# A change to a kernel

A Trainium2 kernel in Tile for eight cores. Each change is traced through the code before it is run; then its result is given, and at the end why.

## The inputs

From the reference program:

~~~python
D_MODEL = 1024
BATCH = 1
SEQ = 256
DEPTH = 1
HEAD_DIM = 64
HEADS_DIFF = 4
HEADS_MOBA = 8
N_HEADS_TOTAL = HEADS_DIFF + HEADS_MOBA
DIFF_WIDTH = HEADS_DIFF * 2 * HEAD_DIM
MOBA_WIDTH = HEADS_MOBA * HEAD_DIM
MIX_WIDTH = DIFF_WIDTH + MOBA_WIDTH
IN_PROJ_WIDTH = 3 * MIX_WIDTH
DIFF_Q_BLOCK = 128
MOBA_BLOCK = 256
MOBA_TOPK = 3
MOBA_Q_CHUNK = 16
NUM_BUCKETS = 32
MAX_DISTANCE = 2048
N_GROUPS = 4
EXPERTS_PER_GROUP = 8
N_EXPERTS = N_GROUPS * EXPERTS_PER_GROUP
EXPERTS_PER_TOKEN = 2
EXPERT_HIDDEN = 256
DISPATCH_CHUNK = 256
RMS_EPS = 1e-6
NEG_INF = -1e30
kernel_name = 'hybrid_diffattn_moba_hier_moe'
_drawn_inputs = setup_float32
def setup_float32(seed: int = 0) -> dict:
    key = jax.random.key(0)
    ks = jax.random.split(key, 20)
    f32 = jnp.float32
    def nrm(k, shape, scale):
        return jax.random.normal(k, shape, f32) * scale
    def gain(k, shape):
        return 1.0 + 0.05 * jax.random.normal(k, shape, f32)
    return {
        'x': nrm(ks[0], (BATCH, SEQ, D_MODEL), 1.0),
        'norm1_g': gain(ks[1], (DEPTH, D_MODEL)),
        'w_in': nrm(ks[2], (DEPTH, D_MODEL, IN_PROJ_WIDTH), D_MODEL ** -0.5),
        'diff_q_g': gain(ks[3], (DEPTH, HEAD_DIM)),
        'diff_k_g': gain(ks[4], (DEPTH, HEAD_DIM)),
        'lambda_q1': nrm(ks[5], (DEPTH, HEAD_DIM), 0.1),
        'lambda_k1': nrm(ks[6], (DEPTH, HEAD_DIM), 0.1),
        'lambda_q2': nrm(ks[7], (DEPTH, HEAD_DIM), 0.1),
        'lambda_k2': nrm(ks[8], (DEPTH, HEAD_DIM), 0.1),
        'diff_sub_g': gain(ks[9], (DEPTH, 2 * HEAD_DIM)),
        'moba_q_g': gain(ks[10], (DEPTH, HEAD_DIM)),
        'moba_k_g': gain(ks[11], (DEPTH, HEAD_DIM)),
        'rel_bias': nrm(ks[12], (NUM_BUCKETS, N_HEADS_TOTAL), 0.5),
        'w_out': nrm(ks[13], (DEPTH, MIX_WIDTH, D_MODEL), MIX_WIDTH ** -0.5),
        'norm2_g': gain(ks[14], (DEPTH, D_MODEL)),
        'router_group': nrm(ks[15], (DEPTH, D_MODEL, N_GROUPS), D_MODEL ** -0.5),
        'router_expert': nrm(ks[16], (DEPTH, N_GROUPS, D_MODEL, EXPERTS_PER_GROUP), D_MODEL ** -0.5),
        'w_gate': nrm(ks[17], (DEPTH, N_EXPERTS, D_MODEL, EXPERT_HIDDEN), D_MODEL ** -0.5),
        'w_up': nrm(ks[18], (DEPTH, N_EXPERTS, D_MODEL, EXPERT_HIDDEN), D_MODEL ** -0.5),
        'w_down': nrm(ks[19], (DEPTH, N_EXPERTS, EXPERT_HIDDEN, D_MODEL), EXPERT_HIDDEN ** -0.5),
    }
def setup_float32(seed=0):
    import zlib
    import numpy as np
    out = dict(_drawn_inputs(seed))
    spreads = {}
    factors = {'lambda_q1': 8.0, 'moba_q_g': 3.675, 'moba_k_g': 3.434}
    for name, (base, spread) in spreads.items():
        noise = np.random.default_rng([zlib.crc32(name.encode()), seed]).standard_normal(out[name].shape)
        drawn = base * np.exp(spread * noise) if base else spread * noise
        out[name] = __import__('jax').numpy.asarray(drawn.astype(out[name].dtype))
    for name, factor in factors.items():
        out[name] = (out[name] * factor).astype(out[name].dtype)
    return out
def setup_inputs():
    return {k: jnp.asarray(v).astype(jnp.bfloat16) for k, v in setup_float32(0).items()}
~~~

## The kernel

This version passes the check below.

~~~python
import contextlib
import math
import numpy as np
from concourse import bass, mybir
from concourse.masks import make_identity
F32 = mybir.dt.float32
F16 = mybir.dt.float16
BF16 = mybir.dt.bfloat16
ACT = mybir.ActivationFunctionType
ALU = mybir.AluOpType
AX = mybir.AxisListType
N_CORES = 8
TOK = 256
D = 1024
KT = 8
SLOTS = 32
CAP = 32
EPL = 4
EPS = 1e-6
NEG = -1e30
LAMBDA_INIT = 0.8 - 0.6 * math.exp(0.0)
ALL = ("core_a", "core_b", "hbm")
def input_shard_spec():
    return {
        "w_in": (None, None, "core_a"),
        "w_gate": (None, ALL, None, None),
        "w_up": (None, ALL, None, None),
        "w_down": (None, ALL, None, None),
    }
def _t5_bucket(n):
    n = np.maximum(n, 0)
    nf = np.maximum(n, 1).astype(np.float32)
    large = 16 + (np.log(nf / np.float32(16)) / np.float32(math.log(2048 / 16)) * np.float32(16)).astype(np.int32)
    return np.where(n < 16, n, np.minimum(large, 31))
def _bucket_onehot():
    b = np.zeros((33, 384), np.float16)
    dist = 255 - np.arange(384)
    bk = _t5_bucket(dist)
    for j in range(32):
        b[j] = (bk == j) & (dist >= 0)
    b[32] = dist < 0
    return b
P_ISD, P_NISD, P_EXPO, P_ISD8, P_NISD8, P_END = 0, 1, 2, 3, 4, 5
def _core_table():
    t = np.zeros((N_CORES, 128, P_END), np.float32)
    for c in range(N_CORES):
        isd = 1.0 if c < 4 else 0.0
        t[c, :, P_ISD] = isd
        t[c, :, P_NISD] = 1.0 - isd
        t[c, :, P_EXPO] = -0.5 * isd
        t[c, :, P_ISD8] = 0.125 * isd
        t[c, :, P_NISD8] = 0.125 * (1.0 - isd)
    return t.reshape(N_CORES * 128, P_END)
def kernel(tc, ins, outs):
    nc = tc.nc
    out = outs[0]
    group = [list(range(N_CORES))]
    x, w_in, w_out = ins["x"], ins["w_in"], ins["w_out"]
    oh33_d = nc.inline_tensor(_bucket_onehot(), name="const_oh")
    core_d = nc.inline_tensor(_core_table(), name="core_table")
    with (
        tc.sbuf_pool(name="sb", bufs=1) as sb,
        tc.psum_pool(name="pj", bufs=1) as pj,
        tc.psum_pool(name="ps", bufs=7) as ps,
        tc.manual_schedule(),
        contextlib.ExitStack() as stack,
    ):
        T2 = range(2)
        def one(name, shape=(128, 512), dt=F32):
            return ps.tile(list(shape), dt, name=name, tag="b")
        def mm(o, l, r, first, last=True):
            nc.tensor.matmul(o, l, r, start=first, stop=last, skip_group_check=True)
        idt = sb.tile([128, 128], F16, name="idt")
        blkt = sb.tile([128, 128], F16, name="blkt")
        trit = sb.tile([128, 128], F16, name="trit")
        jmt = sb.tile([128, 128], F16, name="jmt")
        iot = sb.tile([128, SLOTS], F16, name="iot")
        oh33 = sb.tile([33, 384], F16, name="oh33")
        ctab = sb.tile([128, P_END], F32, name="ctab")
        xt = sb.tile([128, 2, D], BF16, name="xt")
        win = sb.tile([128, 3, KT, 128], BF16, name="win")
        rb = sb.tile([33, 12], BF16, name="rb")
        g1 = sb.tile([128, 8], BF16, name="g1")
        g2 = sb.tile([128, 8], BF16, name="g2")
        gq4 = sb.tile([128, 4], BF16, name="gq4")
        subg = sb.tile([128, 1], BF16, name="subg")
        lamt = sb.tile([1, 4, 64], BF16, name="lamt")
        g2r = sb.tile([8, 128], BF16, name="g2r")
        g2f = sb.tile([128, 8], F32, name="g2f")
        rtE = sb.tile([128, 4, 64], BF16, name="rtE")
        rtG = sb.tile([128, 8, 4], BF16, name="rtG")
        wout = sb.tile([128, KT, 128], BF16, name="wout")
        wor = sb.tile([128, D], BF16, name="wor")
        dz = sb.tile([128, 512], BF16, name="dz")
        nc.vector.memset(dz[:], 0.0)
        extra = sb.tile([128, 2, D], BF16, name="extra")
        nc.vector.memset(extra[:], 0.0)
        identb = sb.tile([128, 128], BF16, name="identb")[:]
        lam_names = ["lambda_q1", "lambda_q2", "lambda_k1", "lambda_k2"]
        gq_names = ["diff_q_g", "diff_k_g", "moba_q_g", "moba_k_g"]
        wv = w_in[0].rearrange("(p k) (s c) -> s p k c", p=128, s=3)
        nc.sync.dma_start(out=xt[:, 0], in_=x[0, 0:128, :])
        pid_a = nc.scalar.partition_id()
        nc.sync.dma_start(out=g1[:], in_=ins["norm1_g"][0].rearrange("(p k) -> p k", k=8))
        nc.sync.dma_start(out=xt[:, 1], in_=x[0, 128:256, :])
        nc.gpsimd.memset(rb[:], NEG)
        nc.sync.dma_start(out=oh33[:], in_=oh33_d[:, :])
        nc.gpsimd.dma_start(out=rb[0:32, :], in_=ins["rel_bias"][:, :])
        make_identity(nc, identb)
        off_a = (pid_a % 4) * 128
        nc.scalar.dma_start(out=win[:, 0], in_=wv[0][:, :, bass.ds(off_a, 128)])
        nc.scalar.preload_act_table_set("natural_log_exp_and_others")
        pid_s = nc.sync.partition_id()
        off_s = (pid_s % 4) * 128
        my_cols = bass.ds(pid_s * 128, 128)
        nc.sync.dma_start(out=win[:, 1], in_=wv[1][:, :, bass.ds(off_s, 128)])
        nc.sync.dma_start(out=ctab[:], in_=core_d[my_cols, :])
        nc.sync.dma_start(out=win[:, 2], in_=wv[2][:, :, bass.ds(off_s, 128)])
        pid_v = nc.vector.partition_id()
        for i in range(4):
            nc.gpsimd.dma_start(out=gq4[:, i:i + 1], in_=bass.AP(tensor=ins[gq_names[i]], offset=0, ap=[[0, 2], [1, 64], [1, 1]]))
        for i in range(4):
            nc.gpsimd.dma_start(out=lamt[:, i], in_=ins[lam_names[i]][0:1, :])
        nc.gpsimd.dma_start(out=subg[:], in_=ins["diff_sub_g"][0].rearrange("(p o) -> p o", o=1))
        nc.gpsimd.dma_start(out=g2[:], in_=ins["norm2_g"][0].rearrange("(p k) -> p k", k=8))
        nc.gpsimd.memset(jmt[:], 0.0)
        nc.gpsimd.affine_select(out=jmt[:], in_=jmt[:], compare_op=ALU.not_equal, fill=1.0, base=-127, pattern=[[1, 128]], channel_multiplier=1)
        pid_g = nc.gpsimd.partition_id()
        ya_y = [sb.tile([128, 8, 128], F16, name=f"yall{t}") for t in T2]
        wpa = sb.tile([128, 8, 36], F16, name="wpa")
        ssa = [sb.tile([128, 8, 1], F32, name=f"ssa{t}") for t in T2]
        x1a = [sb.tile([128, 8, 128], F16, name=f"x1a{t}") for t in T2]
        ya0 = sb.tile([128, 8, 2, 64], BF16, name="ya0")
        fa0 = sb.tile([128, 2, 8, 64], BF16, name="fa0")
        ya = [sb.tile([128, 8, 64], BF16, name=f"ya1{t}") for t in T2]
        fa = [sb.tile([128, 8, 64], BF16, name=f"fa1{t}") for t in T2]
        bufs = [b[:] for b in [wout, wpa, ya0, fa0] + ssa + ya_y + x1a + ya + fa]
        cc = stack.enter_context(tc.collective(replica_groups=group, shared_outs=bufs, sems=14))
        sems = list(cc.sems)
        def gather_to(dst, src):
            s = sems.pop()
            cc.remote_dma_broadcast_einops(dst, src, remote_sem=s, repeat="R p f -> S p R f")
            return s, dst
        def scatter_to(dst, src):
            s = sems.pop()
            cc.remote_dma_broadcast_einops(dst, src, remote_sem=s, rearrange="R p S c -> S p R c")
            return s, dst
        def arrive(h):
            cc.wait_inc(h[0], 16, acquire=[h[1]])
        junkp = pj.tile([128, 512], F32, name="junkp", tag="j")
        lamp = junkp[:, 448:450]
        def warm(n, cols=448):
            for _ in range(n):
                nc.tensor.matmul(junkp[:, 0:cols], dz[:, 0:128], dz[:, 0:cols], start=True, stop=True)
        ones = sb.tile([128, 128], F16, name="ones")
        nc.vector.memset(ones[:], 1.0)
        qz = sb.tile([128, 2, TOK], F16, name="qz")
        nc.vector.memset(qz[:], 0.0)
        ve = sb.tile([128, 2, 2, 129], F16, name="ve")
        nc.vector.memset(ve[:, :, :, 128:129], 1.0)
        onef = sb.tile([1, 128], F32, name="onef")
        nc.vector.memset(onef[:], 1.0)
        eps = sb.tile([128, 1], F32, name="eps")
        nc.vector.memset(eps[:], EPS)
        eps128 = sb.tile([128, 1], F32, name="eps128")
        nc.vector.memset(eps128[:], 128 * EPS)
        nc.vector.memset(blkt[:], 0.0)
        for i in T2:
            nc.vector.memset(blkt[64 * i:64 * i + 64, 64 * i:64 * i + 64], 1.0 / 64)
        nc.vector.tensor_copy(idt[:], identb)
        ident, blk = idt[:], blkt[:]
        tri, jmat, iota = trit[:], jmt[:], iot[:]
        warm(5)
        xv = xt[:].rearrange("p t (c k) -> p t k c", k=8)
        hT = sb.tile([128, KT, TOK], F16, name="hT")
        xT = sb.tile([128, 2, KT, 128], BF16, name="xT")
        ss1 = sb.tile([128, 2], F32, name="ss1")
        junk = sb.tile([128, D], F32, name="junk")
        g1f = sb.tile([128, 8], F32, name="g1f")
        rb16 = sb.tile([33, 16], BF16, name="rb16")
        rb2 = sb.tile([33, 2], BF16, name="rb2")
        urow = sb.tile([2, 384], BF16, name="urow")
        bias = sb.tile([128, 2, 256], BF16, name="bias")
        tpd = [one(f"tpd{t}", (128, 5, 128), BF16) for t in T2]
        tpa = [one(f"tpa{t}", (128, 3, 128), BF16) for t in T2]
        def x_transposes(t):
            for k in range(5):
                nc.tensor.transpose(tpd[t][:, k], xv[:, t, k], identb)
            for k in range(3):
                nc.tensor.transpose(tpa[t][:, k], xv[:, t, 5 + k], identb)
        def x_gain(t):
            ts = slice(t * 128, (t + 1) * 128)
            nc.vector.tensor_tensor(hT[:, 0:5, ts], tpd[t][:], g1f[:, 0:5].unsqueeze(2).to_broadcast([128, 5, 128]), ALU.mult)
            for k in range(3):
                nc.scalar.activation(hT[:, 5 + k, ts], tpa[t][:, k], ACT.Copy, scale=g1f[:, 5 + k:6 + k])
        nc.scalar.activation(junk[:], xt[:, 0], ACT.Square, accum_out=ss1[:, 0:1])
        nc.vector.tensor_copy(g1f[:], g1[:])
        x_transposes(0)
        x_gain(0)
        nc.vector.tensor_copy(rb16[:, 0:8].rearrange("p (h j) -> p h j", j=2), rb[:, 0:4].unsqueeze(2).to_broadcast([33, 4, 2]))
        nc.vector.tensor_copy(rb16[:, 8:16], rb[:, 4:12])
        nc.vector.tensor_copy(rb2[:], rb16[:, bass.ds(pid_v * 2, 2)])
        x_transposes(1)
        x_gain(1)
        up = one("up", (2, 384))
        nc.tensor.matmul(up[:], rb2[:], oh33[:], start=True, stop=True)
        nc.scalar.activation(urow[:], up[:], ACT.Copy)
        junkd = sb.tile([128, D], F32, name="junkd")
        nc.vector.scalar_tensor_tensor(junkd[:], xt[:, 1], 1.0, xt[:, 1], ALU.mult, ALU.mult, accum_out=ss1[:, 1:2])
        for j in T2:
            row = urow[j:j + 1, :]
            windows = bass.AP(tensor=row.tensor, offset=row.offset, ap=[list(row.ap[0]), [1, 128], [1, 256]])
            nc.sync.dma_start(out=bias[:, j], in_=windows)
        nc.sync.dma_start(out=wor[:], in_=w_out[0, my_cols, :])
        nc.sync.dma_start(out=rtE[:].rearrange("p g (k e) -> p g k e", k=8), in_=ins["router_expert"][0].rearrange("g (p k) e -> p g k e", k=8))
        nc.sync.dma_start(out=rtG[:], in_=ins["router_group"][0].rearrange("(p k) g -> p k g", k=8))
        nc.sync.dma_start(out=g2r[:].rearrange("k (j c) -> k j c", j=2), in_=ins["norm2_g"][0].rearrange("(j k c) -> k j c", j=2, k=8))
        wgu, wd = [], []
        for e in range(EPL):
            wgu.append(sb.tile([128, KT, 2, 256], BF16, name=f"wgu{e}"))
            wd.append(sb.tile([128, 2, D], BF16, name=f"wd{e}"))
        pieces = []
        for e in range(EPL):
            for wi, nm in enumerate(("w_gate", "w_up")):
                for j in range(2):
                    src = ins[nm][0, e, j * 512:(j + 1) * 512, :].rearrange("(k c) f -> c k f", k=8)
                    pieces.append((wgu[e][64 * j:64 * j + 64, :, wi], src))
        for n in range(2):
            for e in range(EPL):
                src = ins["w_down"][0, e].rearrange("(m p) c -> p m c", p=128)
                w = 256 if (n, e) == (1, EPL - 1) else 512
                for c in range(n * 512, n * 512 + 512, w):
                    pieces.append((wd[e][:, :, c:c + w], src[:, :, c:c + w]))
        issued = []
        def load_pieces(n, after=None):
            for _ in range(n):
                o_, i_ = pieces[len(issued)]
                d = nc.sync.dma_start(out=o_, in_=i_)
                behind = [issued[-4]] if len(issued) >= 4 else []
                for b in behind + ([after] if after is not None else []):
                    tc.add_manual_dep(d.ins, b.ins.name, mybir.DependencyInfo(mybir.DependencyClass.Sync, mybir.DependencyReason.DATA), reason="pace weight loads")
                issued.append(d)
        load_pieces(9)
        vmask = sb.tile([128, 2, 128], F32, name="vmask")
        lprod = sb.tile([1, 2, 64], F32, name="lprod")
        lsum = sb.tile([1, 2], F32, name="lsum")
        lexp = sb.tile([128, 2], F32, name="lexp")
        nlam = sb.tile([128, 3], F32, name="nlam")
        lr1 = sb.tile([128, 2], F32, name="lr1")
        rs1 = sb.tile([128, 2], F32, name="rs1")
        ub = sb.tile([128, 2], BF16, name="ub")
        gm1 = sb.tile([128, 1], F32, name="gm1")
        gm2 = sb.tile([128, 1], F32, name="gm2")
        gqk = sb.tile([128, 1], F32, name="gqk")
        ygain = sb.tile([128, 1], F32, name="ygain")
        sq = sb.tile([128, 2, TOK], BF16, name="sq")
        rsq = sb.tile([128, 2, TOK], F32, name="rsq")
        kn = sb.tile([128, TOK], F16, name="kn")
        rg = sb.tile([128, KT, 36], F16, name="rg")
        nc.vector.tensor_scalar(ub[:], ss1[:], EPS / D, EPS * EPS, ALU.mult, ALU.add)
        for t in T2:
            nc.vector.tensor_copy(xT[:, t, 0:5], tpd[t][:])
        for t in T2:
            nc.vector.tensor_copy(xT[:, t, 5:8], tpa[t][:])
        qp = one("qp", (128, TOK))
        for k in range(KT):
            nc.tensor.matmul(qp[:], win[:, 0, k], hT[:, k], start=(k == 0), stop=(k == KT - 1))
        nc.scalar.activation(sq[:, 0], qp[:], ACT.Square)
        kp = one("kp", (128, TOK))
        for k in range(6):
            nc.tensor.matmul(kp[:], win[:, 1, k], hT[:, k], start=(k == 0), stop=False)
        msq = one("msq", (128, TOK))
        for t in T2:
            mm(msq[:, t * 128:(t + 1) * 128], ub[:, t:t + 1].to_broadcast([128, 128]), ident, t == 0)
        mm(msq[:], blk, sq[:, 0], False)
        for k in range(6, KT):
            nc.tensor.matmul(kp[:], win[:, 1, k], hT[:, k], start=False, stop=(k == KT - 1))
        nc.scalar.activation(rsq[:, 0], msq[:], ACT.Ln)
        nc.scalar.activation(rsq[:, 0], rsq[:, 0], ACT.Exp, scale=-0.5)
        nc.vector.tensor_tensor(gm1[:], gq4[:, 0:1], gq4[:, 1:2], ALU.mult)
        nc.vector.tensor_tensor(gm2[:], gq4[:, 2:3], gq4[:, 3:4], ALU.mult)
        nc.vector.tensor_scalar(gm1[:], gm1[:], ctab[:, P_ISD8:P_ISD8 + 1], None, ALU.mult)
        nc.vector.scalar_tensor_tensor(gqk[:], gm2[:], ctab[:, P_NISD8:P_NISD8 + 1], gm1[:], ALU.mult, ALU.add)
        msk = one("msk", (128, TOK))
        for t in T2:
            mm(msk[:, t * 128:(t + 1) * 128], ub[:, t:t + 1].to_broadcast([128, 128]), ident, t == 0)
        nc.scalar.activation(sq[:, 1], kp[:], ACT.Square)
        mm(msk[:], blk, sq[:, 1], False)
        for j in T2:
            p0 = 64 * j
            nc.vector.scalar_tensor_tensor(qz[p0:p0 + 64, j], qp[p0:p0 + 64], gqk[p0:p0 + 64], rsq[p0:p0 + 64, 0], ALU.mult, ALU.mult)
        nc.scalar.activation(rsq[:, 1], msk[:], ACT.Ln)
        nc.scalar.activation(rsq[:, 1], rsq[:, 1], ACT.Exp, scale=-0.5)
        nc.scalar.activation(lr1[:], ss1[:], ACT.Ln, bias=eps[:], scale=1.0 / D)
        nc.scalar.activation(rs1[:], lr1[:], ACT.Exp, scale=-0.5)
        nc.vector.tensor_tensor(kn[:], kp[:], rsq[:, 1], ALU.mult)
        nc.gpsimd.memset(vmask[:], 1.0)
        nc.gpsimd.tensor_copy(vmask[:, 0, 64:128], ctab[:, P_ISD:P_ISD + 1].to_broadcast([128, 64]))
        nc.gpsimd.tensor_copy(vmask[:, 1, 0:64], ctab[:, P_ISD:P_ISD + 1].to_broadcast([128, 64]))
        nc.gpsimd.tensor_tensor(lprod[:], lamt[:, 0:2], lamt[:, 2:4], ALU.mult)
        lj = sb.tile([1, 2, 64], F32, name="lj")
        for i in T2:
            nc.scalar.activation(lj[:, i], lprod[:, i], ACT.Copy, accum_out=lsum[:, i:i + 1])
        nc.gpsimd.tensor_tensor(
            rg[:, :, 0:32].rearrange("p k (g e) -> p k g e", g=4), rtE[:].rearrange("p g (k e) -> p k g e", k=8),
            g2[:].unsqueeze(2).unsqueeze(3).to_broadcast([128, 8, 4, 8]), ALU.mult)
        nc.gpsimd.tensor_tensor(rg[:, :, 32:36], rtG[:], g2[:].unsqueeze(2).to_broadcast([128, 8, 4]), ALU.mult)
        nc.gpsimd.tensor_scalar(ygain[:], subg[:], (1.0 - LAMBDA_INIT) * math.sqrt(128.0), ctab[:, P_ISD:P_ISD + 1], ALU.mult, ALU.mult)
        nc.gpsimd.tensor_tensor(ygain[:], ygain[:], ctab[:, P_NISD:P_NISD + 1], ALU.add)
        ho = sems.pop()
        for j in T2:
            cc.remote_dma_broadcast_einops(
                wout[:, :, j * 64:(j + 1) * 64], wor[:, j * 512:(j + 1) * 512].rearrange("p (s c) -> p s c", s=8),
                remote_sem=ho, rearrange="R p S c -> S p R c")
        nc.gpsimd.memset(trit[:], 1.0)
        nc.gpsimd.affine_select(out=trit[:], in_=trit[:], compare_op=ALU.is_ge, fill=0.0, base=0, pattern=[[1, 128]], channel_multiplier=-1)
        nc.gpsimd.affine_select(out=trit[:], in_=trit[:], compare_op=ALU.not_equal, fill=-512.0, base=0, pattern=[[1, 128]], channel_multiplier=-1)
        nc.gpsimd.iota(iot[:], pattern=[[1, SLOTS]], base=-512, channel_multiplier=0, allow_small_or_imprecise_dtypes=True)
        vp = [one(f"vp{t}", (128, 128)) for t in T2]
        for t in T2:
            for k in range(KT):
                mm(vp[t][:], hT[:, k, t * 128:(t + 1) * 128], win[:, 2, k], k == 0, k == KT - 1)
        S0 = one("S0", (128, 2, 128))
        S1 = one("S1", (128, 2, 256))
        mm(S0[:], jmat, bias[:, :, 128:256], True)
        mm(S1[:], jmat, bias[:], True)
        ST0 = one("ST0", (128, 2, 128))
        for j in T2:
            mm(ST0[:, j], bias[:, j, 128:256], jmat, j == 0)
        for j in T2:
            mm(S0[:, j], qz[:, j, 0:128], kn[:, 0:128], False)
        for j in T2:
            mm(S1[:, j], qz[:, j, 128:256], kn[:], False)
        nmax = sb.tile([128, 2, 2], F16, name="nmax")
        nc.vector.scalar_tensor_tensor(ve[:, :, 0, 0:128], vp[0][:].unsqueeze(1).to_broadcast([128, 2, 128]), rs1[:, 0:1], vmask[:], ALU.mult, ALU.mult)
        nc.vector.tensor_reduce(nmax[:, 0], S0[:], AX.X, ALU.max, negate=True)
        nc.vector.tensor_reduce(nmax[:, 1], S1[:], AX.X, ALU.max, negate=True)
        ST1 = one("ST1", (128, 2, 2, 128))
        for j in T2:
            mm(ST0[:, j], kn[:, 0:128], qz[:, j, 0:128], False)
        for j in T2:
            for kt in T2:
                mm(ST1[:, j, kt], bias[:, j, kt * 128:(kt + 1) * 128], jmat, j == 0 and kt == 0)
        for j in T2:
            for kt in T2:
                mm(ST1[:, j, kt], kn[:, kt * 128:(kt + 1) * 128], qz[:, j, 128:256], False)
        for j in T2:
            mm(ST0[:, j], nmax[:, 0, j:j + 1].to_broadcast([128, 128]), ident, False)
        wtp = [one(f"wtp{i}", (128, 4, 128), BF16) for i in T2]
        worT = sb.tile([128, KT, 128], BF16, name="worT")
        worv = wor[:].rearrange("p (c k) -> p k c", k=8)
        for k in range(4):
            nc.tensor.transpose(wtp[0][:, k], worv[:, k], identb)
        for j in T2:
            mm(ST1[:, j], nmax[:, 1, j:j + 1].to_broadcast([128, 128]), ident.unsqueeze(1).to_broadcast([128, 2, 128]), False)
        for k in range(4):
            nc.tensor.transpose(wtp[1][:, k], worv[:, 4 + k], identb)
        E0 = sb.tile([128, 2, 128], F16, name="E0")
        E1 = sb.tile([128, 2, 2, 128], F16, name="E1")
        nc.scalar.activation(E0[:], ST0[:], ACT.Exp)
        nc.tensor.matmul(lamp, onef[:], lsum[:], start=True, stop=True)
        nc.scalar.activation(lexp[:], lamp, ACT.Exp)
        nc.gpsimd.tensor_scalar(nlam[:, 0:1], lexp[:, 1:2], lexp[:, 0:1], -LAMBDA_INIT, ALU.subtract, ALU.add)
        nc.gpsimd.tensor_scalar(nlam[:, 1:2], nlam[:, 0:1], ctab[:, P_ISD:P_ISD + 1], ctab[:, P_NISD:P_NISD + 1], ALU.mult, ALU.add)
        nc.scalar.activation(E1[:], ST1[:], ACT.Exp)
        nc.vector.scalar_tensor_tensor(ve[:, :, 1, 0:128], vp[1][:].unsqueeze(1).to_broadcast([128, 2, 128]), rs1[:, 1:2], vmask[:], ALU.mult, ALU.mult)
        nc.vector.tensor_copy(worT[:, 0:4], wtp[0][:])
        O = [[one(f"O{t}{j}", (128, 129)) for j in T2] for t in T2]
        for j in T2:
            mm(O[0][j][:], E0[:, j], ve[:, j, 0], True)
        warm(1)
        for j in T2:
            for kt in T2:
                mm(O[1][j][:], E1[:, j, kt], ve[:, j, kt], kt == 0)
        o0 = sb.tile([128, 2, 129], F32, name="o0")
        rinv = sb.tile([128, 2, 2], F32, name="rinv")
        ratio = sb.tile([128, 2], F32, name="ratio")
        ot = sb.tile([128, 2, 128], F32, name="ot")
        oj = sb.tile([128, 2, 128], F32, name="oj")
        oss = sb.tile([128, 2], F32, name="oss")
        yn = sb.tile([128, 2, 128], F16, name="yn")
        lo = sb.tile([128, 2], F32, name="lo")
        ro = sb.tile([128, 2], F32, name="ro")
        yT = sb.tile([128, 2, 128], F16, name="yT")
        Lp = [one(f"Lp{t}", (128, 36)) for t in T2]
        yps = [one(f"yps{t}", (128, 128), F16) for t in T2]
        wpp = one("wpp", (128, 36))
        wpm = sb.tile([128, 36], F16, name="wpm")
        def sub_norm(t):
            nc.vector.reciprocal(rinv[:, t, 1:2], O[t][1][:, 128:129])
            nc.vector.scalar_tensor_tensor(ratio[:, t:t + 1], o0[:, t, 128:129], nlam[:, 1:2], rinv[:, t, 1:2], ALU.mult, ALU.mult)
            nc.vector.scalar_tensor_tensor(ot[:, t], O[t][1][:, 0:128], ratio[:, t:t + 1], o0[:, t, 0:128], ALU.mult, ALU.add)
            nc.vector.reciprocal(rinv[:, t, 0:1], o0[:, t, 128:129])
            nc.vector.scalar_tensor_tensor(oj[:, t], ot[:, t], rinv[:, t, 0:1], ot[:, t], ALU.mult, ALU.mult, accum_out=oss[:, t:t + 1])
            nc.scalar.activation(lo[:, t:t + 1], oss[:, t:t + 1], ACT.Ln, bias=eps128[:], scale=rinv[:, t, 0:1])
            nc.scalar.activation(ro[:, t:t + 1], lo[:, t:t + 1], ACT.Exp, scale=ctab[:, P_EXPO:P_EXPO + 1])
        def y_out(t):
            nc.vector.tensor_scalar(yn[:, t], ot[:, t], ro[:, t:t + 1], rinv[:, t, 0:1], ALU.mult, ALU.mult)
            nc.tensor.transpose(yps[t][:], yn[:, t], ident)
            return nc.vector.tensor_scalar(yT[:, t], yps[t][:], ygain[:], None, ALU.mult)
        nc.scalar.activation(o0[:, 0], O[0][0][:], ACT.Copy)
        nc.scalar.activation(o0[:, 1], O[1][0][:], ACT.Copy)
        nc.scalar.activation(worT[:, 4:8], wtp[1][:], ACT.Copy)
        sub_norm(0)
        sub_norm(1)
        for t in T2:
            for k in range(KT):
                mm(Lp[t][:], xT[:, t, k], rg[:, k], k == 0)
        for k in range(KT):
            nc.tensor.matmul(wpp[:], worT[:, k], rg[:, k], start=(k == 0), stop=(k == KT - 1))
        nc.vector.tensor_copy(wpm[:], wpp[:])
        warm(5)
        y_out(0)
        warm(2)
        y_done = y_out(1)
        g2p = one("g2p", (128, 8), BF16)
        nc.tensor.transpose(g2p[:], g2r[:], identb[0:8, 0:8])
        nc.scalar.activation(g2f[:], g2p[:], ACT.Copy)
        warm(3)
        load_pieces(2, y_done)
        hy = [gather_to(ya_y[0][:], yT[:, 0])]
        hw = gather_to(wpa[:], wpm[:])
        hy.append(gather_to(ya_y[1][:], yT[:, 1]))
        xs = sb.tile([128, 2, 128], BF16, name="xs")
        nc.vector.tensor_copy(xs[:].rearrange("p t (j c) -> p t j c", j=2), xt[:].rearrange("p t (j c) -> p t j c", j=2)[:, :, :, bass.ds(pid_v * 64, 64)])
        zt = [one(f"zt{t}", (128, 128)) for t in T2]
        for t in T2:
            mm(zt[t][:], identb, xs[:, t], True)
        x1s = sb.tile([128, 2, 128], F32, name="x1s")
        x1m = sb.tile([128, 2, 128], F16, name="x1m")
        ssm = sb.tile([128, 2], F32, name="ssm")
        gm = sb.tile([128, 2], F32, name="gm")
        pen = sb.tile([128, 2, 4], F32, name="pen")
        me = sb.tile([128, 2, 32], F32, name="me")
        v8 = sb.tile([128, 2, 8], F32, name="v8")
        M = sb.tile([128, 2, EPL], F16, name="M")
        L = sb.tile([128, 2, 4], F32, name="L")
        ss2 = sb.tile([128, 2], F32, name="ss2")
        lr2 = sb.tile([128, 2], F32, name="lr2")
        rs2 = sb.tile([128, 2], F32, name="rs2")
        oh = sb.tile([128, 2, EPL, SLOTS], F16, name="oh")
        ohs = sb.tile([128, 2, EPL, SLOTS], F16, name="ohs")
        pps = [one(f"pps{t}", (128, 1 + t, EPL)) for t in T2]
        hx, hs = [], []
        def z_of(t):
            for r in range(8):
                mm(zt[t][:], ya_y[t][:, r], wout[:, r], False)
        def logits_of(t):
            for r in range(8):
                mm(Lp[t][:], ya_y[t][:, r], wpa[:, r], False)
        def send(t):
            nc.scalar.activation(oj[:, t], zt[t][:], ACT.Square, accum_out=ssm[:, t:t + 1])
            hs.append(gather_to(ssa[t][:], ssm[:, t:t + 1]))
            d = nc.scalar.activation(x1m[:, t], zt[t][:], ACT.Copy)
            hx.append(gather_to(x1a[t][:], x1m[:, t]))
            nc.scalar.activation(x1s[:, t], zt[t][:], ACT.Copy)
            return d
        def r_mask(t):
            nc.vector.tensor_reduce(gm[:, t:t + 1], Lp[t][:, 32:36], AX.X, ALU.max)
            nc.vector.tensor_scalar(pen[:, t], Lp[t][:, 32:36], gm[:, t:t + 1], NEG, ALU.is_lt, ALU.mult)
            nc.vector.tensor_tensor(
                me[:, t].rearrange("p (g e) -> p g e", g=4), Lp[t][:, 0:32].rearrange("p (g e) -> p g e", g=4),
                pen[:, t].unsqueeze(2).to_broadcast([128, 4, 8]), ALU.add)
        def r_top(t):
            nc.vector.max(v8[:, t], me[:, t])
            nc.vector.tensor_scalar(M[:, t], me[:, t, bass.ds(pid_v * EPL, EPL)], v8[:, t, 1:2], None, ALU.is_ge)
        def r_rs(t):
            nc.scalar.activation(ssj[:], ssa[t][:].rearrange("p r o -> p (r o)"), ACT.Copy, accum_out=ss2[:, t:t + 1])
            nc.scalar.activation(lr2[:, t:t + 1], ss2[:, t:t + 1], ACT.Ln, bias=eps[:], scale=1.0 / D)
            nc.scalar.activation(rs2[:, t:t + 1], lr2[:, t:t + 1], ACT.Exp, scale=-0.5)
        def r_slots(t):
            nc.vector.tensor_tensor(
                oh[:, t], iota.unsqueeze(1).to_broadcast([128, EPL, SLOTS]),
                pps[t][:, 0].unsqueeze(2).to_broadcast([128, EPL, SLOTS]), ALU.is_equal)
        def r_scale(t):
            nc.vector.tensor_scalar(ohs[:, t], oh[:, t], rs2[:, t:t + 1], None, ALU.mult)
        ssj = sb.tile([128, 8], F32, name="ssj")
        cc.wait_inc(ho, 32, acquire=[wout[:]])
        arrive(hy[0])
        z_of(0)
        send(0)
        arrive(hw)
        logits_of(0)
        r_mask(0)
        r_top(0)
        arrive(hy[1])
        logits_of(1)
        r_mask(1)
        z_of(1)
        x1_done = send(1)
        r_top(1)
        load_pieces(len(pieces) - len(issued), x1_done)
        mm(pps[0][:, 0], tri, M[:, 0], True)
        warm(3)
        mm(pps[1][:, 0], ones[:], M[:, 0], True)
        mm(pps[1][:, 0], tri, M[:, 1], False)
        for t in T2:
            mm(pps[1][:, 1], ones[:], M[:, t], False)
        arrive(hs[0])
        r_rs(0)
        r_slots(0)
        r_scale(0)
        r_slots(1)
        for t in T2:
            nc.scalar.activation(L[:, t], Lp[t][:, 32:36], ACT.Copy)
        arrive(hs[1])
        r_rs(1)
        r_scale(1)
        nc.scalar.preload_act_table_set("silu_and_others")
        warm(10, 96)
        xsel = sb.tile([128, KT, EPL * SLOTS], F16, name="xsel")
        gps = [one(f"gp{j}", (128, 2, EPL * SLOTS)) for j in range(4)]
        for t in T2:
            arrive(hx[t])
            for j in range(8):
                mm(gps[j // 2][:, j % 2], x1a[t][:, j], ohs[:, t].rearrange("p e s -> p (e s)"), t == 0 and j % 2 == 0)
        for j in range(4):
            if j < 3:
                nc.vector.tensor_tensor(xsel[:, 2 * j:2 * j + 2], gps[j][:], g2f[:, 2 * j:2 * j + 2].unsqueeze(2).to_broadcast([128, 2, EPL * SLOTS]), ALU.mult)
            else:
                for i in T2:
                    nc.scalar.activation(xsel[:, 2 * j + i], gps[j][:, i], ACT.Copy, scale=g2f[:, 2 * j + i:2 * j + i + 1])
        ppsS = sb.tile([128, 2, EPL], F32, name="ppsS")
        cint = sb.tile([128, 1], mybir.dt.int32, name="cint")
        for t in T2:
            nc.scalar.activation(ppsS[:, t], pps[t][:, 0], ACT.Copy)
        nc.vector.tensor_reduce(cint[:], pps[1][:, 1], AX.X, ALU.max)
        zg = sb.tile([128, 2, 4], F32, name="zg")
        za = sb.tile([128, 2, 4], F32, name="za")
        zl = sb.tile([128, 2, EPL], F32, name="zl")
        v12 = sb.tile([128, 2], F32, name="v12")
        gsum = sb.tile([128, 2], F32, name="gsum")
        rd = sb.tile([128, 2], F32, name="rd")
        wt = sb.tile([128, 2, EPL], F16, name="wt")
        rs2b = rs2[:].unsqueeze(2).to_broadcast([128, 2, 4])
        nc.gpsimd.tensor_tensor(v12[:], v8[:, :, 0], v8[:, :, 1], ALU.add)
        nc.gpsimd.tensor_tensor(zg[:], L[:], gm[:].unsqueeze(2).to_broadcast([128, 2, 4]), ALU.subtract)
        nc.gpsimd.tensor_scalar(zl[:], me[:, :, bass.ds(pid_g * EPL, EPL)], 2.0, None, ALU.mult)
        nc.gpsimd.tensor_tensor(zl[:], zl[:], v12[:].unsqueeze(2).to_broadcast([128, 2, EPL]), ALU.subtract)
        nc.gpsimd.tensor_tensor(zg[:], zg[:], rs2b, ALU.mult)
        nc.gpsimd.tensor_tensor(zl[:], zl[:], rs2b, ALU.mult)
        nc.scalar.activation(zg[:], zg[:], ACT.Tanh, scale=0.5)
        nc.scalar.activation(zl[:], zl[:], ACT.Tanh, scale=0.5)
        nc.vector.tensor_scalar(za[:], zg[:], -1.0, 1.0, ALU.mult, ALU.add)
        nc.vector.reciprocal(za[:], za[:])
        nc.vector.scalar_tensor_tensor(zg[:], zg[:], 1.0, za[:], ALU.add, ALU.mult)
        nc.vector.tensor_reduce(gsum[:], zg[:], AX.X, ALU.add)
        nc.vector.reciprocal(rd[:], gsum[:])
        nc.vector.scalar_tensor_tensor(zl[:], zl[:], 1.0, rd[:].unsqueeze(2).to_broadcast([128, 2, EPL]), ALU.add, ALU.mult)
        nc.vector.tensor_scalar(wt[:], zl[:], 0.5, None, ALU.mult)
        ohw = sb.tile([128, 2, EPL, SLOTS], F16, name="ohw")
        cw = sb.tile([128, 2, 128], F16, name="cw")
        for t in T2:
            nc.vector.tensor_tensor(ohw[:, t], oh[:, t], wt[:, t].unsqueeze(2).to_broadcast([128, EPL, SLOTS]), ALU.mult)
        osel = sb.tile([128, D], BF16, name="osel")
        hids = []
        def up_gate(e):
            gu = one(f"gu{e}", (128, 4, SLOTS))
            for k2 in range(0, KT, 2):
                for wi in T2:
                    for m in T2:
                        for k in (k2, k2 + 1):
                            mm(gu[:, wi * 2 + m], wgu[e][:, k, wi, m * 128:(m + 1) * 128], xsel[:, k, e * SLOTS:(e + 1) * SLOTS], wi == 0 and m == 0 and k == 0)
            sg = sb.tile([128, 2, SLOTS], F32, name=f"sg{e}")
            hid = sb.tile([128, 2, SLOTS], BF16, name=f"hid{e}")
            nc.scalar.activation(sg[:], gu[:, 0:2], ACT.Silu)
            nc.vector.tensor_tensor(hid[:], gu[:, 2:4], sg[:], ALU.mult)
            hids.append(hid)
        def overflow():
            wtx = sb.tile([128, 2, EPL], F32, name="wtx")
            dg = sb.tile([128, 2, 128], F16, name="dg")
            xf = sb.tile([128, KT, TOK], F16, name="xf")
            hidT = sb.tile([128, EPL, 2, 2, 128], BF16, name="hidT")
            nc.vector.scalar_tensor_tensor(wtx[:], ppsS[:], float(CAP - 512), wt[:], ALU.is_ge, ALU.mult)
            nc.vector.scalar_tensor_tensor(wtx[:], ppsS[:], -128.0, wtx[:], ALU.is_lt, ALU.mult)
            for t in T2:
                nc.vector.tensor_scalar(dg[:, t], ident, rs2[:, t:t + 1], None, ALU.mult)
            for j in range(4):
                xp = one(f"xp{j}", (128, 2, TOK))
                for i in T2:
                    for t in T2:
                        mm(xp[:, i, t * 128:(t + 1) * 128], x1a[t][:, 2 * j + i], dg[:, t], t == 0 and i == 0)
                nc.vector.tensor_tensor(xf[:, 2 * j:2 * j + 2], xp[:], g2f[:, 2 * j:2 * j + 2].unsqueeze(2).to_broadcast([128, 2, TOK]), ALU.mult)
            for e in range(EPL):
                ht = one(f"oht{e}", (128, 2, 2, 128), BF16)
                for t in T2:
                    gu = one(f"ogu{e}{t}", (128, 2, 256))
                    for k in range(KT):
                        mm(gu[:], xf[:, k, t * 128:(t + 1) * 128], wgu[e][:, k], k == 0)
                    sg = sb.tile([128, 256], F32, name=f"osg{e}{t}")
                    hid = sb.tile([128, 256], BF16, name=f"ohid{e}{t}")
                    nc.scalar.activation(sg[:], gu[:, 0], ACT.Silu)
                    nc.vector.scalar_tensor_tensor(hid[:], gu[:, 1], wtx[:, t, e:e + 1], sg[:], ALU.mult, ALU.mult)
                    for m in T2:
                        nc.tensor.transpose(ht[:, t, m], hid[:, m * 128:(m + 1) * 128], identb)
                nc.vector.tensor_copy(hidT[:, e], ht[:])
            for t in T2:
                for n in T2:
                    dps = one(f"od{t}{n}")
                    for e in range(EPL):
                        for m in T2:
                            mm(dps[:], hidT[:, e, t, m], wd[e][:, m, n * 512:(n + 1) * 512], e == 0 and m == 0)
                    nc.vector.tensor_copy(extra[:, t, n * 512:(n + 1) * 512], dps[:])
        up_gate(0)
        up_gate(1)
        warm(4)
        count = nc.values_load(cint[0:1, 0:1], engines=[mybir.EngineType.PE, mybir.EngineType.Activation, mybir.EngineType.DVE], min_val=0, max_val=TOK)
        with tc.If(count > CAP):
            overflow()
        cwp = one("cwp", (128, 2, 128), F16)
        for t in T2:
            nc.tensor.transpose(cwp[:, t], ohw[:, t].rearrange("p e s -> p (e s)"), ident)
        nc.vector.tensor_copy(cw[:], cwp[:])
        up_gate(2)
        up_gate(3)
        ym0 = sb.tile([128, 8, 2, 64], BF16, name="ym0")
        ym1 = sb.tile([128, 2, 512], BF16, name="ym1")
        def down(dps, e, c0, w):
            p = slice(SLOTS * e, SLOTS * e + SLOTS)
            for m in T2:
                mm(dps[p], hids[e][:, m], wd[e][:, m, c0:c0 + w], m == 0, m == 1)
        def combine(name, t, c0, w):
            cps = one(name, (128, w))
            mm(cps[:], identb, extra[:, t, c0:c0 + w], True, False)
            return cps
        def add_slots(cps, t, c0, w):
            mm(cps[:], cw[:, t], osel[:, c0:c0 + w], False)
        dn0 = [one(f"dn0{h}", (128, 256)) for h in T2]
        for e in range(EPL):
            for h in T2:
                down(dn0[h], e, 256 * h, 256)
        nc.vector.tensor_copy(osel[:, 0:256], dn0[0][:])
        nc.scalar.activation(osel[:, 256:512], dn0[1][:], ACT.Copy)
        c0 = [one("c00"), combine("c10", 1, 0, 512)]
        mm(c0[0][:], cw[:, 0], osel[:, 0:512], True)
        add_slots(c0[1], 1, 0, 512)
        nc.vector.tensor_tensor(ym0[:, :, 0], c0[0][:].rearrange("p (s c) -> p s c", s=8), extra[:, 0, 0:512].rearrange("p (s c) -> p s c", s=8), ALU.add)
        nc.scalar.activation(ym0[:, :, 1], c0[1][:].rearrange("p (s c) -> p s c", s=8), ACT.Copy)
        h0 = sems.pop()
        cc.remote_dma_broadcast_einops(ya0[:], ym0[:], remote_sem=h0, rearrange="R p S t c -> S p R t c")
        dn1 = [one(f"dn1{h}", (128, 256)) for h in T2]
        for e in range(EPL):
            for h in T2:
                down(dn1[h], e, 512 + 256 * h, 256)
        nc.vector.tensor_copy(osel[:, 512:768], dn1[0][:])
        nc.scalar.activation(osel[:, 768:1024], dn1[1][:], ACT.Copy)
        c1 = [[one(f"c{t}10", (128, 256)), combine(f"c{t}11", t, 768, 256)] for t in T2]
        for t in T2:
            mm(c1[t][0][:], cw[:, t], osel[:, 512:768], True)
            add_slots(c1[t][1], t, 768, 256)
            nc.vector.tensor_tensor(ym1[:, t, 0:256], c1[t][0][:], extra[:, t, 512:768], ALU.add)
            nc.scalar.activation(ym1[:, t, 256:512], c1[t][1][:], ACT.Copy)
        ha = [scatter_to(ya[t][:], ym1[:, t].rearrange("p (s c) -> p s c", s=8)) for t in T2]
        fin0 = sb.tile([128, 2, 64], BF16, name="fin0")
        fin1 = sb.tile([128, 2, 64], BF16, name="fin1")
        fps0 = one("fps0", (128, 128))
        cc.wait_inc(h0, 16, acquire=[ya0[:]])
        for r in range(8):
            mm(fps0[:], identb, ya0[:, r].rearrange("p t c -> p (t c)"), r == 0)
        nc.vector.tensor_tensor(fin0[:], fps0[:].rearrange("p (t c) -> p t c", t=2), x1s[:, :, 0:64], ALU.add)
        h0 = sems.pop()
        cc.remote_dma_broadcast_einops(fa0[:], fin0[:], remote_sem=h0, repeat="R p t c -> S p t R c")
        warm(3)
        hf = []
        for t in T2:
            fps = one(f"fps1{t}", (128, 64))
            arrive(ha[t])
            for r in range(8):
                mm(fps[:], identb, ya[t][:, r], r == 0)
            nc.vector.tensor_tensor(fin1[:, t], fps[:], x1s[:, t, 64:128], ALU.add)
            hf.append(gather_to(fa[t][:], fin1[:, t]))
        cc.wait_inc(h0, 16, acquire=[fa0[:]])
        for t, q in ((0, nc.sync), (1, nc.scalar)):
            q.dma_start(out=out[0, t * 128:(t + 1) * 128, 0:512], in_=fa0[:, t].rearrange("p r c -> p (r c)"))
        for t, q in ((0, nc.sync), (1, nc.scalar)):
            arrive(hf[t])
            q.dma_start(out=out[0, t * 128:(t + 1) * 128, 512:1024], in_=fa[t][:].rearrange("p r c -> p (r c)"))
~~~

## The check

Each version is built for the chip and then run in the instruction-level simulator with its race detector on. The run must end, and the outputs must be finite and agree with the reference within bounds. A version can fail by a data race, a semaphore race, a deadlock, NaN or inf, wrong values, a read of memory that it has not written, or a refusal by the build. The simulator fills memory that was never written with NaN and refuses most reads of bytes that still belong to an earlier tile. Tile gives a tile its slot at its first write; tiles of one tag take their slots in the order in which the code first writes them, while other ready work may be reordered; a deadlock over slots is found when the kernel is built.

## Change 1, to the kernel above

~~~diff
--- before.py
+++ after.py
@@ -507,7 +507,7 @@
         r_rs(1)
         r_scale(1)
         nc.scalar.preload_act_table_set("silu_and_others")
-        warm(10, 96)
+        warm(2)
         xsel = sb.tile([128, KT, EPL * SLOTS], F16, name="xsel")
         gps = [one(f"gp{j}", (128, 2, EPL * SLOTS)) for j in range(4)]
         for t in T2:
@@ -553,72 +553,85 @@
         for t in T2:
             nc.vector.tensor_tensor(ohw[:, t], oh[:, t], wt[:, t].unsqueeze(2).to_broadcast([128, EPL, SLOTS]), ALU.mult)
         osel = sb.tile([128, D], BF16, name="osel")
-        hids = []
-        def up_gate(e):
-            gu = one(f"gu{e}", (128, 4, SLOTS))
-            for k2 in range(0, KT, 2):
-                for wi in T2:
-                    for m in T2:
-                        for k in (k2, k2 + 1):
-                            mm(gu[:, wi * 2 + m], wgu[e][:, k, wi, m * 128:(m + 1) * 128], xsel[:, k, e * SLOTS:(e + 1) * SLOTS], wi == 0 and m == 0 and k == 0)
-            sg = sb.tile([128, 2, SLOTS], F32, name=f"sg{e}")
-            hid = sb.tile([128, 2, SLOTS], BF16, name=f"hid{e}")
-            nc.scalar.activation(sg[:], gu[:, 0:2], ACT.Silu)
-            nc.vector.tensor_tensor(hid[:], gu[:, 2:4], sg[:], ALU.mult)
-            hids.append(hid)
+        gu = one("gu", (128, 2, 256))
+        sg = sb.tile([128, 256], F32, name="sg")
+        hid = sb.tile([128, 256], BF16, name="hid")
+        hidT = sb.tile([128, 2, 128], BF16, name="hidT")
+        def up_gate(k, e, wi, nw):
+            p = slice(SLOTS * e, SLOTS * e + SLOTS)
+            mm(gu[p, wi:wi + nw], xsel[:, k, p], wgu[e][:, k, wi:wi + nw], k == 0 and wi == 0)
+        def silu(p):
+            nc.scalar.activation(sg[p], gu[p, 0], ACT.Silu)
+        def hidden(p):
+            nc.vector.tensor_tensor(hid[p], gu[p, 1], sg[p], ALU.mult)
+        def transpose(p):
+            ht = one(f"ht{p.start}", (128, 2, p.stop - p.start), BF16)
+            for m in T2:
+                nc.tensor.transpose(ht[:, m], hid[p, m * 128:(m + 1) * 128], identb[p, p])
+            nc.vector.tensor_copy(hidT[:, :, p], ht[:])
         def overflow():
             wtx = sb.tile([128, 2, EPL], F32, name="wtx")
             dg = sb.tile([128, 2, 128], F16, name="dg")
             xf = sb.tile([128, KT, TOK], F16, name="xf")
-            hidT = sb.tile([128, EPL, 2, 2, 128], BF16, name="hidT")
+            hidX = sb.tile([128, EPL, 2, 2, 128], BF16, name="hidX")
             nc.vector.scalar_tensor_tensor(wtx[:], ppsS[:], float(CAP - 512), wt[:], ALU.is_ge, ALU.mult)
             nc.vector.scalar_tensor_tensor(wtx[:], ppsS[:], -128.0, wtx[:], ALU.is_lt, ALU.mult)
             for t in T2:
                 nc.vector.tensor_scalar(dg[:, t], ident, rs2[:, t:t + 1], None, ALU.mult)
+            banks = [one(f"ob{i}") for i in range(4)]
+            ht = one("oht", (128, 2, 2, 128), BF16)
             for j in range(4):
-                xp = one(f"xp{j}", (128, 2, TOK))
+                xp = banks[j][:].rearrange("p (i c) -> p i c", i=2)
                 for i in T2:
                     for t in T2:
                         mm(xp[:, i, t * 128:(t + 1) * 128], x1a[t][:, 2 * j + i], dg[:, t], t == 0 and i == 0)
-                nc.vector.tensor_tensor(xf[:, 2 * j:2 * j + 2], xp[:], g2f[:, 2 * j:2 * j + 2].unsqueeze(2).to_broadcast([128, 2, TOK]), ALU.mult)
+                nc.vector.tensor_tensor(xf[:, 2 * j:2 * j + 2], xp, g2f[:, 2 * j:2 * j + 2].unsqueeze(2).to_broadcast([128, 2, TOK]), ALU.mult)
             for e in range(EPL):
-                ht = one(f"oht{e}", (128, 2, 2, 128), BF16)
                 for t in T2:
-                    gu = one(f"ogu{e}{t}", (128, 2, 256))
+                    og = banks[(2 * e + t) % 4][:].rearrange("p (i c) -> p i c", i=2)
                     for k in range(KT):
-                        mm(gu[:], xf[:, k, t * 128:(t + 1) * 128], wgu[e][:, k], k == 0)
-                    sg = sb.tile([128, 256], F32, name=f"osg{e}{t}")
-                    hid = sb.tile([128, 256], BF16, name=f"ohid{e}{t}")
-                    nc.scalar.activation(sg[:], gu[:, 0], ACT.Silu)
-                    nc.vector.scalar_tensor_tensor(hid[:], gu[:, 1], wtx[:, t, e:e + 1], sg[:], ALU.mult, ALU.mult)
+                        mm(og, xf[:, k, t * 128:(t + 1) * 128], wgu[e][:, k], k == 0)
+                    osg = sb.tile([128, 256], F32, name=f"osg{e}{t}")
+                    ohid = sb.tile([128, 256], BF16, name=f"ohid{e}{t}")
+                    nc.scalar.activation(osg[:], og[:, 0], ACT.Silu)
+                    nc.vector.scalar_tensor_tensor(ohid[:], og[:, 1], wtx[:, t, e:e + 1], osg[:], ALU.mult, ALU.mult)
                     for m in T2:
-                        nc.tensor.transpose(ht[:, t, m], hid[:, m * 128:(m + 1) * 128], identb)
-                nc.vector.tensor_copy(hidT[:, e], ht[:])
+                        nc.tensor.transpose(ht[:, t, m], ohid[:, m * 128:(m + 1) * 128], identb)
+                nc.vector.tensor_copy(hidX[:, e], ht[:])
             for t in T2:
                 for n in T2:
-                    dps = one(f"od{t}{n}")
+                    dps = banks[2 * t + n]
                     for e in range(EPL):
                         for m in T2:
-                            mm(dps[:], hidT[:, e, t, m], wd[e][:, m, n * 512:(n + 1) * 512], e == 0 and m == 0)
+                            mm(dps[:], hidX[:, e, t, m], wd[e][:, m, n * 512:(n + 1) * 512], e == 0 and m == 0)
                     nc.vector.tensor_copy(extra[:, t, n * 512:(n + 1) * 512], dps[:])
-        up_gate(0)
-        up_gate(1)
-        warm(4)
+        most, last = slice(0, 3 * SLOTS), slice(3 * SLOTS, 4 * SLOTS)
+        for k in range(KT):
+            for e in range(3):
+                up_gate(k, e, 0, 2)
+        silu(most)
+        hidden(most)
+        for k in range(KT):
+            up_gate(k, 3, 0, 1)
+        silu(last)
         count = nc.values_load(cint[0:1, 0:1], engines=[mybir.EngineType.PE, mybir.EngineType.Activation, mybir.EngineType.DVE], min_val=0, max_val=TOK)
         with tc.If(count > CAP):
             overflow()
+        transpose(most)
         cwp = one("cwp", (128, 2, 128), F16)
         for t in T2:
             nc.tensor.transpose(cwp[:, t], ohw[:, t].rearrange("p e s -> p (e s)"), ident)
         nc.vector.tensor_copy(cw[:], cwp[:])
-        up_gate(2)
-        up_gate(3)
+        for k in range(KT):
+            up_gate(k, 3, 1, 1)
+        hidden(last)
+        transpose(last)
         ym0 = sb.tile([128, 8, 2, 64], BF16, name="ym0")
         ym1 = sb.tile([128, 2, 512], BF16, name="ym1")
         def down(dps, e, c0, w):
             p = slice(SLOTS * e, SLOTS * e + SLOTS)
             for m in T2:
-                mm(dps[p], hids[e][:, m], wd[e][:, m, c0:c0 + w], m == 0, m == 1)
+                mm(dps[p], hidT[:, m, p], wd[e][:, m, c0:c0 + w], m == 0, m == 1)
         def combine(name, t, c0, w):
             cps = one(name, (128, w))
             mm(cps[:], identb, extra[:, t, c0:c0 + w], True, False)
~~~

### Trace

1. The hunks, in order.
 - `warm(10, 96)` becomes `warm(2)`, which writes only `junkp` columns 0 to 447.
 - The tiles `gu0..3`, `sg0..3`, `hid0..3` become one `gu` (128, 2, 256) F32 of tag "b", one `sg`, one `hid`, and a new `hidT` (128, 2, 128) BF16.
 - `up_gate` now makes `xsel` the stationary operand and the weights the moving one. `silu`, `hidden` and `transpose` become separate helpers.
 - `overflow` uses four named banks `ob0..3` and one `oht` in place of rotating tiles, and its transposed tile is renamed `hidX`.
 - The main sequence is split into `most` (partitions 0 to 95) and `last` (96 to 127), on both sides of the `tc.If`. `warm(4)` goes.
 - `down` reads `hidT[:, m, p]` in place of `hids[e][:, m]`.

2. Does `warm(2)` damage live data? It writes 448 columns with `start=True`. `lamp` occupies columns 448 to 449 of that bank, and `lexp` read it long before. `dz` was memset at the top. No wait hung on either warm call. Closed.

3. Shapes of `up_gate`. At k=0, e=0: stationary `xsel[:, 0, 0:32]` is [128, 32], moving `wgu[0][:, 0, 0:2]` is [128, 2, 256], so N=512, and the output `gu[0:32, 0:2]` is [32, 2, 256]. That is 512 fp32 values, exactly 2 KiB, one bank. At k=3, e=2 the output is partitions 64 to 95. At e=3 the calls are (k, 3, 0, 1) and (k, 3, 1, 1), N=256 each, output at partition 96. The Trainium skill's page on TensorE admits column tiles starting at 0/32/64/96. The F16 and BF16 operands have merely exchanged sides. Legal.

4. Do the accumulation groups spoil one another in the shared bank? For k=0 the order is e=0 start, e=1 start, e=2 start, and only then k=1 for e=0. If a start cleared the whole bank on all partitions, e=0 would lose its k=0 term at k=1. The Trainium skill's PSUM page says the cleared zone is the bank times the quadrants written, and that groups in different quadrants are independent. With M=32 each expert owns exactly one quadrant, so e=1's start leaves partitions 0 to 31 alone. All eight k terms add up.

5. Expert 3 has two halves in one quadrant. Gate: `k == 0 and wi == 0` is true, so quadrant 3 is cleared across all 512 columns, and columns 0 to 255 are then set. Up, k=0: `wi == 0` is false, so there is no start; columns 256 to 511 have clear bits, hence overwrite, and k=1..7 add. Does anything set those bits in between? Between the halves come `overflow()`, `transpose(most)` and the `cwp` transposes, all in other tiles. `gu` is still owned because `hidden(last)` reads it later, so no other tile can get its slot. The up half begins clean.

6. Bank conflicts on `gu`. `silu(most)` on ScalarE and `hidden(most)` on VectorE read partitions 0 to 95 before TensorE writes 96 to 127; these quadrants are disjoint. `silu(last)` reads quadrant 3 columns 0 to 255 and the later up half writes the same quadrant at columns 256 to 511. Could these meet? Both accesses are to the tile `gu`, and Tile serializes accesses of two engines to one bank within a tensor, so the up matmul waits for `silu(last)`. `hidden(last)` waits for the k=7 matmul by its data dependency. No unordered pair remains.

7. Slots of tag "b". Before `gu`, the tiles possibly still held are `pps0`, `pps1` and `gp0..gp3`; with `gu` that makes 7. `zt` and `Lp` have their last reads (`x1s`, the `L` copies) earlier in the code than the `gps` writes. The releases of `pps` (`ppsS`, `cint`) and `gp` (`xsel`) come before the `If`.

8. Slots in the `If`: `gu` stays live, `ob0..3` take four and `oht` one: 6 of 7. All others are released by instructions before the block, so no instruction there waits for something after it. Afterwards the first writes run `ht0`, `cwp`, `ht96`, `dn00`, `dn01`, `c10`, `c00`; each predecessor's last reader (`hidT` copy, `cw` copy) stands earlier in the code, and `gu` is freed by `hidden(last)`. No cycle of slots.

9. Reuse inside `overflow`. `og = banks[(2 * e + t) % 4]`: e=0 t=0 gives bank 0, e=1 t=1 gives bank 3, e=3 t=1 gives 7 % 4 = 3. Each group starts at k=0 on all 128 partitions over the full bank, after `xf` or `osg`/`ohid` was read from it; the dependency is on the same tile. The down accumulations use banks 0 to 3 with a start at e=0, m=0. `ht` is rewritten for e=1 only after the copy to `hidX[:, 0]`. All four (t, m) regions are written before each copy. Both the values and the order hold.

10. `transpose(most)`: in is `hid[0:96, m*128:...]`, identity `identb[0:96, 0:96]`, out `ht[:, m]` [128, 96] BF16. `transpose(last)`: in is `hid[96:128, ...]`, identity `identb[96:128, 96:128]`, a diagonal block and so a true 32x32 identity, out [128, 32]. Both operands start at partition 96, an admitted row tile. The PSUM page warns that 2-byte transposes write in pairs: 96 and 32 are even, runs are unit step, and the offsets 192 and 64 bytes are multiples of 4. Could different row tiles meet in one bank? `ht0` and `ht96` are separate tiles; in `ht96` both transposes use row tile 96. Dtypes agree (BF16).

11. Are all bytes written before reading? `sg` and `hid` are filled as 0 to 95 and 96 to 127 before their transposes. `hidT[:, :, 0:96]` and `[:, :, 96:128]` cover all 128 columns before `down`. Unused slots of `xsel` are zero sums, so they stay finite.

12. Index meaning: `gu[32e+s, wi, f]` is gate or up for hidden f. `hidT[q, m, 32e+s]` is hidden m*128+q, which matches `wd[e][:, m]` with rows `(m p)`. The `down` operand is [128, 32] as before. The product is unchanged.

13. Engine rules: `hidden` has one PSUM and one SBUF input; output and inputs share the start partition, 0 or 96. ScalarE writes SBUF. Space grows by about 512 bytes for `hidT`, since the merged `sg` and `hid` equal the removed ones; small.

14. Weighing. No fault has been followed to a failure. The riskiest access is the unstarted up half of expert 3 in the bank shared with three other experts; `k == 0 and wi == 0` on the gate half clears that quadrant, and the live `gu` keeps others off. Next in risk is the row tile at 96 in `transpose(last)`, admitted by the TensorE page. The forecast is that the version will pass.

Verdict before the run: it passes the check (chance of passing: 84 in 100).

### Result

The version passed the check.

## Why change 1 passed

A near version deadlocked:

~~~text
concourse.bass_interp.DeadlockException: Deadlock detected!
Tile xp0_757 (needed by I-748, BassTileConditionalBlock from kernel.py::617) is waiting for a slot of tag 'b' of pool 'ps' (bufs=7); only 1 of that tag's slots is held (by gu_697), but this control-flow block can't start until as many are free as its body uses.
If the tiles on a line above must be live at the same time, raise bufs= for their tag or give some of them another tag.
Core 0, ins I-950, InstMatmult from kernel.py::570 deadlocked waiting for instruction I-748, BassTileConditionalBlock from kernel.py::617 to start in instruction I-950
[cut]
~~~

From that version to this one:

~~~diff
--- before.py
+++ after.py
@@ -579,16 +579,17 @@
             for t in T2:
                 nc.vector.tensor_scalar(dg[:, t], ident, rs2[:, t:t + 1], None, ALU.mult)
+            banks = [one(f"ob{i}") for i in range(4)]
+            ht = one("oht", (128, 2, 2, 128), BF16)
             for j in range(4):
-                xp = one(f"xp{j}", (128, 2, TOK))
+                xp = banks[j][:].rearrange("p (i c) -> p i c", i=2)
                 for i in T2:
                     for t in T2:
                         mm(xp[:, i, t * 128:(t + 1) * 128], x1a[t][:, 2 * j + i], dg[:, t], t == 0 and i == 0)
-                nc.vector.tensor_tensor(xf[:, 2 * j:2 * j + 2], xp[:], g2f[:, 2 * j:2 * j + 2].unsqueeze(2).to_broadcast([128, 2, TOK]), ALU.mult)
+                nc.vector.tensor_tensor(xf[:, 2 * j:2 * j + 2], xp, g2f[:, 2 * j:2 * j + 2].unsqueeze(2).to_broadcast([128, 2, TOK]), ALU.mult)
             for e in range(EPL):
-                ht = one(f"oht{e}", (128, 2, 2, 128), BF16)
                 for t in T2:
-                    og = one(f"ogu{e}{t}", (128, 2, 256))
+                    og = banks[(2 * e + t) % 4][:].rearrange("p (i c) -> p i c", i=2)
                     for k in range(KT):
-                        mm(og[:], xf[:, k, t * 128:(t + 1) * 128], wgu[e][:, k], k == 0)
+                        mm(og, xf[:, k, t * 128:(t + 1) * 128], wgu[e][:, k], k == 0)
                     osg = sb.tile([128, 256], F32, name=f"osg{e}{t}")
                     ohid = sb.tile([128, 256], BF16, name=f"ohid{e}{t}")
@@ -600,5 +601,5 @@
             for t in T2:
                 for n in T2:
-                    dps = one(f"od{t}{n}")
+                    dps = banks[2 * t + n]
                     for e in range(EPL):
                         for m in T2:
~~~

The likeliest break was the PSUM tag "b" across `with tc.If(count > CAP)`. `gu` is written before the block and used after it, where `up_gate(k, 3, 1, 1)` writes it and `hidden(last)` reads it, so it keeps one of the 7 slots while the block runs.

The deciding rule comes from the near version's message: this control-flow block cannot start until as many slots are free as its body uses, at most the tag's 7. That body named 4 `xp`, 4 `oht`, 8 `ogu` and 4 `od` tiles, 20 in all, on a tag of 7. With only one slot "held (by gu_697)", 6 were free and the block still could not start, so its demand was all 7 slots. I-950, which the hunk numbers place at the `nc.tensor.transpose` line of `transpose(p)` (line 570), comes after the block and waited for it; the block waited for the slot of `gu`, which is freed only by `hidden(last)` after the block.

Here `banks = [one(f"ob{i}") for i in range(4)]` and a single `oht` bring the body to 5 tiles, and `og` and `dps` reuse the banks; 5 + 1 = 6 fits in 7. In the first kernel the same rotating tiles were safe because `hid0` and `hid1` had consumed `gu0` and `gu1` before the block, and no other tile of the tag was needed both before and after it.

The near version failed at build, so nothing reached a chip.

The trace in hindsight. The forecast was right. Step 8 decided it: `gu` live, `ob0..3` and `oht` make "6 of 7", the count that the near version's message shows to matter. Step 5 supplies the reason that `gu` outlives the block.

The pass settles the slot cycles of steps 7 and 8 and that the build accepts the operands of steps 3 and 10. The claims on zero regions and bank sharing in steps 4 to 6 rest on the code, skill pages and Tile's serializing; on a chip they are not run.

To carry over. When a change keeps a PSUM tile live across a conditional block, count the tiles of its tag that the body names and check that they fit beside the held one, since the block needs its slots free before it starts.
